# A change to a kernel

A Trainium2 kernel in Tile for eight cores. Each change is traced through the code before it is run; then its result is given, and at the end why.

## The inputs

From the reference program:

~~~python
D_MODEL = 1024
BATCH = 1
SEQ = 1024
DEPTH = 1
CHUNK = 64
HEAD_DIM = 64
A_Q_HEADS = 8
A_KV_HEADS = 2
A_GROUP = A_Q_HEADS // A_KV_HEADS
A_WINDOW = 128
A_BAND = A_WINDOW // CHUNK
B_HEADS = 8
B_LEFT_CHUNKS = 8
B_BAND = B_LEFT_CHUNKS + 1
B_REL_CLIP = 256
T5_BUCKETS = 32
T5_MAX_DIST = 128
D_FF = 4 * D_MODEL
EPS = 1e-6
SCALE = HEAD_DIM ** -0.5
NEG = -1e30
A_Q_W = A_Q_HEADS * HEAD_DIM
A_KV_W = A_KV_HEADS * HEAD_DIM
B_W = B_HEADS * HEAD_DIM
MIX_W = A_Q_W + B_W
IN_W = A_Q_W + 2 * A_KV_W + 3 * B_W
kernel_name = "hybrid_swa_sink_chunked_relbias_block"
_drawn_inputs = setup_float32
def setup_float32(seed: int = 0) -> dict:
    key = jax.random.key(0)
    ks = jax.random.split(key, 14)
    f32 = jnp.float32
    nrm = lambda k, shp, sc: jax.random.normal(k, shp, f32) * sc
    return {
        "x": nrm(ks[0], (BATCH, SEQ, D_MODEL), 1.0),
        "w_in": nrm(ks[1], (DEPTH, D_MODEL, IN_W), D_MODEL ** -0.5),
        "b_in": nrm(ks[2], (DEPTH, IN_W), 0.02),
        "w_out": nrm(ks[3], (DEPTH, MIX_W, D_MODEL), MIX_W ** -0.5),
        "sinks": nrm(ks[4], (DEPTH, A_Q_HEADS), 0.5),
        "t5_bias": nrm(ks[5], (T5_BUCKETS, A_Q_HEADS), 0.2),
        "rel_table": nrm(ks[6], (DEPTH, 2 * B_REL_CLIP + 1, B_HEADS), 0.2),
        "g_pre_mix": 1.0 + nrm(ks[7], (DEPTH, D_MODEL), 0.05),
        "g_post_mix": 1.0 + nrm(ks[8], (DEPTH, D_MODEL), 0.05),
        "g_pre_mlp": 1.0 + nrm(ks[9], (DEPTH, D_MODEL), 0.05),
        "g_post_mlp": 1.0 + nrm(ks[10], (DEPTH, D_MODEL), 0.05),
        "w_up": nrm(ks[11], (DEPTH, D_MODEL, D_FF), D_MODEL ** -0.5),
        "w_down": nrm(ks[12], (DEPTH, D_FF, D_MODEL), D_FF ** -0.5),
    }
def setup_float32(seed=0):
    import zlib
    import numpy as np
    out = dict(_drawn_inputs(seed))
    spreads = {}
    factors = {'sinks': 8.0}
    for name, (base, spread) in spreads.items():
        noise = np.random.default_rng([zlib.crc32(name.encode()), seed]).standard_normal(out[name].shape)
        drawn = base * np.exp(spread * noise) if base else spread * noise
        out[name] = __import__('jax').numpy.asarray(drawn.astype(out[name].dtype))
    for name, factor in factors.items():
        out[name] = (out[name] * factor).astype(out[name].dtype)
    return out
def setup_inputs():
    return {k: jnp.asarray(v).astype(jnp.bfloat16) for k, v in setup_float32(0).items()}
~~~

## The kernel

This version passes the check below. Lines that stand in the diff are not repeated here, as marked.

~~~python
from contextlib import ExitStack
import numpy as np
import ml_dtypes
import concourse.bass as bass
from concourse import mybir
from concourse.libnrt import PhysicalAddress, get_fabric
F32 = mybir.dt.float32
BF = mybir.dt.bfloat16
ACT = mybir.ActivationFunctionType
ALU = mybir.AluOpType
AX = ("core_a", "core_b", "hbm")
P = 128
NT = 8
# ... lines 14 to 35 stand in the diff
        "sinks": (None, AX),
        "t5_bias": (None, AX),
        "rel_table": (None, None, AX),
    }
def _t5_onehot():
    starts = [0, 1, 2, 3, 4, 5, 6, 7, 8, 12, 16, 23, 32, 46, 64, 91]
    m = np.zeros((32, 448), np.float32)
    for i in range(319):
        rel = i - 191
        n = abs(rel)
        b = max(j for j in range(16) if starts[j] <= n)
        m[b + (16 if rel > 0 else 0), i] = 1.0
    m[10, 320:448] = 1.0
    return m.astype(ml_dtypes.bfloat16)
def _dst(arm, rank):
    base = arm.logical - arm.logical % 8
    n0 = arm.pa.phys - arm.pa.phys % 8
    for k in range(n0, n0 + 8):
        pa = PhysicalAddress.from_phys(k, node_id=arm.pa.node_id)
        if pa.to_logical() == base + rank:
            mask = get_fabric().get_dma_mask(arm.pa.rid, int(arm.pa.se_id), pa.rid, int(pa.se_id))
            return dict(pid=pa.pnc, routing_id=pa.rid, dma_engine_mask=mask)
    raise AssertionError
def _fused(arm, sem, pairs):
    far_mask, far, near = 0, [], []
    for rank, src, dst in pairs:
        d = _dst(arm, rank)
        end = bass.Dst(dst, rid=d["routing_id"], pnc=d["pid"], write_sem=sem.sem)
        if d["dma_engine_mask"] == 0xFFFF:
            near.append(([src], [end]))
        else:
            far_mask = d["dma_engine_mask"]
            far.append(([src], [end]))
    return [bass.RemoteDMATransfer(dma_engine_mask=far_mask, pieces=far),
            bass.RemoteDMATransfer(dma_engine_mask=0xFFFF ^ far_mask, pieces=near)]
def kernel(tc, ins, outs):
    nc = tc.nc
    x, w_in, b_in, w_out = ins["x"], ins["w_in"], ins["b_in"], ins["w_out"]
    w_up, w_down = ins["w_up"], ins["w_down"]
    out = outs[0]
    PSUM = bass.MemoryType.PSUM
    with tc.manual_schedule(), ExitStack() as es:
        cst = es.enter_context(tc.tile_pool(name="cst", bufs=1))
        wts = es.enter_context(tc.tile_pool(name="wts", bufs=1))
        dram = es.enter_context(tc.tile_pool(name="dram", bufs=1, space=bass.MemoryType.DRAM))
        mix_recv = [cst.tile([P, 8, 64], BF, name=f"mix_recv{s}") for s in range(2)]
        c1 = ExitStack()
        cc = c1.enter_context(tc.collective(
            replica_groups=[list(range(8))], shared_outs=[m[:] for m in mix_recv], sems=2))
        x_sb = wts.tile([P, NT, 1024], BF, name="x_sb")
        w_out_sb = wts.tile([P, 8, 1024], BF, name="w_out_sb")
        w_up_sb = wts.tile([P, 8, 4096], BF, name="w_up_sb")
        w_dn_a = wts.tile([P, 16, 1024], BF, name="w_dn_a")
        st = es.enter_context(tc.tile_pool(name="st", bufs=1))
        ea = ExitStack()
        att = ea.enter_context(tc.tile_pool(name="att", bufs=1))
        wk = ea.enter_context(tc.tile_pool(name="wk", bufs=2))
        chain = []
        SYNC = mybir.DependencyInfo(mybir.DependencyClass.Sync, mybir.DependencyReason.DATA)
        def load(dst, src, window=4):
            d = nc.sync.dma_start(out=dst, in_=src)
            if len(chain) >= window:
                tc.add_manual_dep(d.ins, chain[-window].ins.name, SYNC, reason="load window")
            chain.append(d)
        t5c = cst.tile([32, 1], BF, name="t5c")
        oneh = cst.tile([32, 448], BF, name="oneh")
        idf_d = nc.inline_tensor(np.concatenate(
            [np.eye(P, dtype=np.float32), np.eye(P, dtype=np.float32)[::-1]], 1).astype(ml_dtypes.bfloat16), name="idf_c")
        oneh_d = nc.inline_tensor(_t5_onehot(), name="oneh_c")
        idf = cst.tile([P, 2 * P], BF, name="idf")
        ident, flip = idf[:, 0:P], idf[:, P:2 * P]
        xr = x[0, :, :].rearrange("(t p) d -> p t d", p=P)
        grow = cst.tile([16, P + 1], BF, name="grow")
        nc.vector.memset(grow[:], 0.0)
        grow2 = cst.tile([16, P], BF, name="grow2")
        rel = ins["rel_table"]
# ... lines 112 to 135 stand in the diff
        load(grow[9:11, 64:128], bi[1280:2304].rearrange("(a c) -> a c", a=2)[:, bass.ds(c_q, 64)], 7)
        for a in range(2):
            load(w_sb[:, :, a * 64:(a + 1) * 64], wir[:, :, bass.ds(c_q + a * 768, 64)], 7)
        pa_ = padB[:, :]
        load(TR[:, 0:384], bass.AP(pa_.tensor, pa_.offset + 1, [[1, P], [1, 384]]), 7)
# ... lines 141 to 160 stand in the diff
        KT = att.tile([P, 1024], BF, name="KT")
        V = att.tile([P, NT, P], BF, name="V")
        mixT = [att.tile([P, 4 * P], BF, name=f"mixT{s}") for s in range(2)]
        scs = [att.tile([P, 897], F32, name=f"sc{i}") for i in range(2)]
        pps = [att.tile([P, 897], BF, name=f"pp{i}") for i in range(2)]
        xss = [att.tile([P, 1024], BF, name=f"xs{i}") for i in range(2)]
        pTs = [att.tile([P, 7, P], BF, name=f"pT{i}") for i in range(2)]
        obs = [att.tile([P, P], BF, name=f"ob{i}") for i in range(2)]
        e_sb = att.tile([1, 320], BF, name="e_sb")
        x_own = att.tile([P, 1024], BF, name="x_own")
        ss = cst.tile([P, NT], F32, name="ss")
        rs0 = cst.tile([P, NT], F32, name="rs0")
        gv = cst.tile([P, 16], F32, name="gv")
        gv2 = cst.tile([P, 16], F32, name="gv2")
        bq8 = cst.tile([P, 1], F32, name="bq8")
        bvb = cst.tile([P, P], BF, name="bvb")
        nsnk = cst.tile([P, 1], F32, name="nsnk")
        TB = cst.tile([P, 640], BF, name="TB")
# ... lines 179 to 193 stand in the diff
            load(TR[:, 384:576], bass.AP(ea_.tensor, ea_.offset, [[1, P], [1, 192]]), 7)
            for t in range(4, NT):
                load(x_sb[:, t, :], xr[:, t, :], 6)
            wo = w_out[0, :, :].rearrange("(b r p) d -> b p r d", b=2, p=64)
            wu = w_up[0, :, :].rearrange("(k p) f -> p k f", p=P)
            for b in range(2):
                for r in range(0, 8, 2):
                    load(w_out_sb[b * 64:(b + 1) * 64, r:r + 2, :], wo[b][:, r:r + 2, :])
            for a in range(2):
                load(x_own[a * 64:(a + 1) * 64, :], x[0, bass.ds(pid * 64 + a * 512, 64), :])
            for i, g in enumerate(("g_post_mix", "g_pre_mlp")):
                load(grow2[i * 8:(i + 1) * 8, :], ins[g][0, :].rearrange("(k p) -> k p", p=P))
            for g in range(4):
                for k in range(8):
                    load(w_up_sb[:, k, g * 1024:(g + 1) * 1024], wu[:, k, g * 1024:(g + 1) * 1024])
            for k in range(16):
# ... lines 210 to 236 stand in the diff
            nc.vector.tensor_copy(TB[:, 0:256], TB[:, 256:257].broadcast_to([P, 256]))
# ... lines 238 to 244 stand in the diff
            nc.vector.memset(TA[0:64, 128:192], NEG)
            nc.vector.memset(TA[64:128, 0:64], NEG)
            for i in range(2):
                nc.vector.tensor_copy(scs[i][:, 896:897], nsnk[:])
        def mem():
            nc.gpsimd.memset(QA[64:128, :], 0.0)
            nc.gpsimd.memset(QB[0:64, :], 0.0)
            for i in range(2):
                nc.gpsimd.memset(pps[i][:, 640:704], 0.0)
        def wq(k):
            nc.vector.tensor_scalar(w_sb[:, k, 0:128], w_sb[:, k, 0:128], gv[:, k:k + 1], None, ALU.mult)
        def wk_(k):
            if k < 5:
                nc.vector.tensor_scalar(w_sb[:, k, 128:384], w_sb[:, k, 128:384], gv[:, k:k + 1], None, ALU.mult)
            else:
                nc.scalar.activation(w_sb[:, k, 128:384], w_sb[:, k, 128:384], ACT.Copy, scale=gv[:, k:k + 1])
        def sq(t):
            junk = wk.tile([P, 1024], BF, name="junk", bufs=1)
            nc.scalar.activation(junk[:], x_sb[:, t, :], ACT.Square, accum_out=ss[:, t:t + 1])
        def rs(t):
            nc.vector.tensor_scalar(rs0[:, t:t + 1], ss[:, t:t + 1], 1.0 / 1024, EPS, ALU.mult, ALU.add)
# ... lines 266 to 282 stand in the diff
        def Qe(g):
            sl, pq = slice(g * 256, (g + 1) * 256), keep["Q", g]
# ... lines 285 to 298 stand in the diff
                    nc.tensor.matmul(keep["V", g][:, i * P:(i + 1) * P], xT[:, k, t * P:(t + 1) * P],
                                     w_sb[:, k, 256:384], start=k == 0, stop=k == 7)
        def Ve(g):
            nc.vector.tensor_tensor(V[:, 2 * g:2 * g + 2, :], keep["V", g].rearrange("p (i c) -> p i c", i=2),
                                    bvb[:].unsqueeze(1).broadcast_to([P, 2, P]), ALU.add)
        def S_(t):
# ... lines 305 to 311 stand in the diff
            a0 = 704 if t > 0 else 768
            nc.tensor.matmul(S[:, a0:896], QA[:, tok], KT[:, t * P - (768 - a0):(t + 1) * P], start=True, stop=True)
# ... lines 314 to 320 stand in the diff
            nc.vector.tensor_tensor_reduce(sc[:, a0:896], S[:, a0:896], TA[:, a0 - 704:192], -1.0, nsnk[:],
                                           ALU.add, ALU.min, nm[:, 1:2])
            keep["M", t] = (sc, nm)
# ... lines 324 to 330 stand in the diff
                                 accum_out=r[:, 1:2])
            keep["E", t] = (pp, r)
# ... lines 333 to 344 stand in the diff
                nc.vector.tensor_copy(pT[:, 4, :], tp[:, 4, :])
                nc.vector.tensor_copy(pT[:, 6, :], tp[:, 6, :])
            rr = wk.tile([P, 2], F32, name="rr", bufs=4)
            nc.vector.reciprocal(rr[:], keep["E", t][1][:])
            keep["pT", t] = (pT, rr)
# ... lines 350 to 356 stand in the diff
            for j in range(5 - nk, 5):
# ... lines 358 to 364 stand in the diff
            nc.scalar.activation(keep["ob", t][:, 64:128], keep["po", t][:, 64:128], ACT.Copy,
                                 scale=keep["pT", t][1][:, 0:1])
        def OT(t):
            nc.tensor.transpose(keep["po", t][:, 128:192].bitcast(BF), keep["ob", t][:], ident)
        def MX(t):
            nc.vector.tensor_copy(mixT[t // 4][:, (t % 4) * P:(t % 4 + 1) * P],
                                  keep["po", t][:, 128:192].bitcast(BF))
        def send(s):
            for arm in tc.SwitchCoreId([mybir.EngineType.Pool], n=128):
                me = arm.logical % 8
                cc.remote_dma_fused(_fused(arm, cc.sems[s], [
                    (r, mixT[s][:, r * 64:(r + 1) * 64], mix_recv[s][:, me, :]) for r in range(8)]))
            cc.wait_inc(cc.sems[s], 64, acquire=[mix_recv[s][:]])
# ... lines 378 to 384 stand in the diff
            nc.vector.tensor_copy(xoT[:], keep["xo"].rearrange("p (k q) -> p k q", k=8))
        def bcol(c):
            return gv2[:, c:c + 8].unsqueeze(2).broadcast_to([P, 8, 64])
        x1s = [st.tile([P, 8, 64], F32, name=f"x1_{s}") for s in range(2)]
# ... lines 389 to 429 stand in the diff
            mp = es.enter_context(tc.tile_pool(name="mp", bufs=1))
            late["mp"] = mp
# ... lines 432 to 446 stand in the diff
                    nc.tensor.matmul(u[:, f, :], w_up_sb[:, k, c:c + P], hT[s][:, k, :], start=k == 0, stop=k == 7)
        def rl(s, g):
            nc.scalar.activation(keep["ur", s, g][:], keep["u", s, g], ACT.Relu)
# ... lines 450 to 478 stand in the diff
                num[name[:-1]](int(name[-1]))
            elif name[:-1] in strm:
# ... lines 481 to 511 stand in the diff
~~~

## The check

Each version is built for the chip and then run in the instruction-level simulator with its race detector on. The run must end, and the outputs must be finite and agree with the reference within bounds. A version can fail by a data race, a semaphore race, a deadlock, NaN or inf, wrong values, a read of memory that it has not written, or a refusal by the build. The simulator fills memory that was never written with NaN and refuses most reads of bytes that still belong to an earlier tile. Tile gives a tile its slot at its first write; tiles of one tag take their slots in the order in which the code first writes them, while other ready work may be reordered; a deadlock over slots is found when the kernel is built. The race detector takes semaphore waits and drains, with what follows from them, as order. Queue order serves between TensorE's matmuls and transposes, except in the row-tile case below; on another engine it does not order a compute instruction's write after an earlier compute instruction's read, whatever the distance. It also counts as data races, when nothing orders them, two engines on one PSUM bank and 32-partition quadrant, reads included; two matmuls from different row tiles of one tiling mode into one bank and quadrant; and two Pool instructions in which different Q7 cores both read or both write the same 16 partitions, the cores being counted from each operand's start partition. A wait on an engine's compute instruction covers its earlier compute instructions. Most reads of SBUF or PSUM bytes last written under another tensor's name are refused, padding included.

## Change 1, to the kernel above

~~~diff
--- before.py
+++ after.py
@@ -14,22 +14,23 @@
 EPS = 1e-6
 NEG = -1e30
 SEQ = """
-sq0 sq1 rs0 pw0 emm:psb0 xs0:xs0 sq2 rs1 ecp nT0:psb1 extA bvm:po0 ev0 sq3 gT:po1 pw1 rs2 gcp bvc
-pw2 xs1:xs1 mem rs3 wq7 nT1:psb0 wq0 wq2 wq5 wq4 wq6 tbm:psb1 wq1 ev1 tbc pw3 wq3 xs2:xs0 Qm0:psa0
-xs3:xs1 wk6 wk2 wk5 wk1 wk4 nT2:psb0 wk0 wk7 wk3 nT3:psb1 Qe0 ev2 Km0:psa1 ev3 sq4 tam:psb0 Vm1:psa0
-Ke0 tac sq6 rs4 pw4 S1:S0 Ve1 Qm1:psa1 sq7 xs4:xs0 M1:sc0 nT4:psb1 sq5 rs6 rs7 pw6 S0:S1 ev4
-Km1:psa0 pw7 E1:pp0 xs6:xs1 rs5 M0:sc1 nT6:psb0 pw5 Ke1 xs7:xs0 PT1:psb1 E0:pp1 Vm0:psa0 xs5:xs1
-PE1:pT0 Qe1 ev6 nT5:psb1 Ve0 S3:S0 ev5 PV1:po1 S2:S1 OA1:ob0 M3:sc0 OB1 PT0:psb0 Qm2:psa1 PE0:pT1
-E3:pp0 M2:sc1 Vm2:psa0 Qe2 PV0:po0 PT3:psb1 Ve2 xoT:psb0 OA0:ob1 PE3:pT0 E2:pp1 OT1 Km2:psa0 xoc MX1
-OB0 PT2:psb1 Ke2 g2T:po1 OT0 PE2:pT1 nT7:psb0 g2c MX0 S5:S0 ev7 PV2:po1 PV3:po0 OA2:ob0 M5:sc0
-Qm3:psa1 OB2 OA3:ob1 OB3 OT2 E5:pp0 Km3:psa0 MX2 OT3 S4:S1 Ke3 MX3 sendA Qe3 PT5:psb1 M4:sc1
-Vm3:psa0 PE5:pT1 E4:pp1 S6:S0 Ve3 PV5:po1 M6:sc0 S7:S1 OA5:ob0 PT4:psb0 OB5 OT5 M7:sc1 soA E6:pp0
-PE4:pT0 E7:pp1 MX5 PT6:psb1 ygA sq1A PV4:po0 PE6:pT1 PT7:psb0 OA4:ob1 OB4 ss1A PE7:pT0 OT4 PV6:po1
-OA6:ob0 MX4 ts1A OB6 PV7:po0 pw1_A OT6 OA7:ob1 MX6 OB7 dg1A OT7 rb1A MX7 re1A sendB re2A sq2A cpA
-ss2A ts2A pw2_A x1gA dg2A soB rb2A sq1B ygB hoA ss1B ts1B upA0:u0 pw1_B dg1B rb1B rlA0 upA3:u1 re1B
-usA0 re2B sq2B upA1:u0 rlA3 cpB usA3 x1gB ss2B rlA1 upA2:u1 ts2B pw2_B usA1 dg2B rb2B rlA2 hoB usA2
-upB3:u0 upB0:u1 rlB3 usB3 upB1:u0 rlB0 usB0 upB2:u1 rlB1 usB1 rlB2 usB2 dn0 dn1 dn2 dn3 dn4 dn5 dn6
-dn7
+sq0 sq1 rs0 pw0 xs0:xs0 sq3 emm:b0 rs1 pw1 bvm:b1 ecp nT0:b2 mem bvc sq2 xs1:xs1 gT:b3 rs3 ev0
+nT1:b0 gcp rs2 wq7 wq5 tbm:b1 ev1 pw2 wq0 wq4 pw3 xs2:xs0 wq1 extA nT2:b2 wq2 xs3:xs1 wq3 nT3:b3 wq6
+ev2 Qm0:b0 ev3 wk5 wk6 wk1 wk2 wk7 tam:b2 wk3 Qm1:b3 wk4 tac Qe0 wk0 sq5 tbc Km0:b2 sq4 rs5 Vm1:b0
+pw5 xs5:xs0 Ke0 Km1:b1 rs4 Ve1 sq6 pw4 xs4:xs1 S1:S0 Ke1 rs6 nT4:b2 M1:sc0 pw6 Qe1 nT5:b0 xs6:xs1
+E1:pp0 S2:S1 ev5 nT6:b1 ev4 sq7 S0:S0 PT1:b3 Vm0:b0 ev6 M2:sc1 Vm2:b2 rs7 Ve0 E2:pp1 pw7 M0:sc0
+Qm2:b1 Ve2 E0:pp0 xs7:xs0 PE1:pT0 PT2:b0 Qe2 PT0:b2 PE2:pT1 PV1:b3 S3:S1 OA1:ob0 PE0:pT0 g2T:b1
+PV2:b0 OB1 g2c xoT:b2 M3:sc1 OA2:ob1 OB2 OT1 Km2:b1 MX1 E3:pp1 xoc PV0:b3 OT2 nT7:b2 MX2 Ke2 PT3:b0
+ev7 OA0:ob0 S5:S0 OB0 PE3:pT1 OT0 Vm3:b1 MX0 M5:sc0 PV3:b2 S4:S1 OA3:ob1 Ve3 OB3 Km3:b0 E5:pp0
+M4:sc1 OT3 Qm3:b3 MX3 E4:pp1 sendA PT5:b1 Ke3 PT4:b2 PE5:pT0 Qe3 PE4:pT1 PV5:b0 S7:S0 OA5:ob0 OB5
+PV4:b1 M7:sc0 OT5 S6:S1 OA4:ob1 OB4 soA:b3 M6:sc1 E7:pp0 MX5 E6:pp1 PT7:b2 OT4 PE7:pT0 sq1A PT6:b0
+MX4 PV7:b2 PE6:pT1 ss1A:b1 OA7:ob0 OB7 ts1A ygA PV6:b0 pw1_A OT7 OA6:ob1 MX7 OB6 dg1A OT6 rb1A:b1
+MX6 re1A sendB re2A sq2A cpA ss2A:b3 ts2A pw2_A xtA:b2 x1gA xeA dg2A soB:b0 rb2A:b1 sq1B hoA ss1B:b3
+ygB upA1:u0 ts1B pw1_B dg1B rb1B:b2 rlA1 upA0:u1 re1B usA1 re2B sq2B upA3:u0 rlA0 cpB usA0 x1gB
+ss2B:b1 rlA3 xtB:b0 ts2B pw2_B upA2:u1 xeB usA3 dg2B rb2B:b3 rlA2 dnA0 hoB usA2 upB3:u0 dnA1 rlB3
+usB3 dnA2 upB2:u1 upB1:u0 rlB2 usB2 dnA4 rlB1 usB1 dnA3 upB0:u1 dnA5 rlB0 usB0 dnA6 dnB0:b2:b1 dnA7
+dnB1 fe1A fe0A fq1A fq0A ftA:b0 fsA:b3 f2A dnB5 fmA fpA foA dnB4 fzA dnB2 dnB3 dnB6 dnB7 fe0B fq0B
+fe1B ftB:b0 fq1B f2B fsB:b3 fmB fpB foB fzB
 """.split()
 def input_shard_spec():
     return {
@@ -112,24 +113,27 @@
         padB = dram.tile([1, 512], BF, name="padB")
         r0 = rel[0, 0:1, :]
         TR = cst.tile([P, 576], BF, name="TR")
-        TR = cst.tile([P, 576], BF, name="TR")
-        nc.scalar.dma_start(out=x_sb[:, 0, :], in_=xr[:, 0, :])
-        nc.scalar.dma_start(out=x_sb[:, 1, :], in_=xr[:, 1, :])
-        nc.scalar.dma_start(out=t5c[:], in_=ins["t5_bias"][:, :])
-        nc.scalar.dma_start(out=oneh[:], in_=oneh_d[:, :])
-        nc.gpsimd.dma_start(out=idf[:], in_=idf_d[:, :])
+        mhalf = cst.tile([P, 2], F32, name="mhalf")
+        nc.vector.memset(mhalf[:], -0.5)
+        warm = cst.tile([P, 1], F32, name="warm")
+        w_sb = att.tile([P, 8, 384], BF, name="w_sb")
+        wir = w_in[0, :, :].rearrange("(k p) c -> p k c", p=P)
+        wdst = w_sb[:, :, 128:384].rearrange("p k (a c) -> p k a c", a=2)
+        bi = b_in[0, :]
+        nc.scalar.dma_start(out=x_sb[:, 2, :], in_=xr[:, 2, :])
         nc.gpsimd.dma_start(out=padB[:, 128:512], in_=rel[0, 0:384, :].rearrange("a b -> b a"))
         nc.gpsimd.dma_start(out=padB[0, 0:128].unsqueeze(1), in_=bass.AP(r0.tensor, r0.offset, [[0, 128], [1, 1]]))
         nc.gpsimd.dma_start(out=grow[0:8, 0:P], in_=ins["g_pre_mix"][0, :].rearrange("(k p) -> k p", p=P))
         nc.gpsimd.dma_start(out=grow[10:11, P:P + 1], in_=ins["sinks"][:, :])
-        load(x_sb[:, 2, :], xr[:, 2, :], 7)
+        load(x_sb[:, 0, :], xr[:, 0, :], 7)
+        load(idf[:], idf_d[:, :], 7)
+        load(x_sb[:, 1, :], xr[:, 1, :], 7)
+        nc.scalar.activation(warm[:], mhalf[:, 0:1], ACT.Exp)
+        nc.scalar.dma_start(out=t5c[:], in_=ins["t5_bias"][:, :])
+        nc.scalar.dma_start(out=oneh[:], in_=oneh_d[:, :])
+        nc.scalar.dma_start(out=x_sb[:, 3, :], in_=xr[:, 3, :])
         pid = nc.sync.partition_id()
-        w_sb = att.tile([P, 8, 384], BF, name="w_sb")
-        wir = w_in[0, :, :].rearrange("(k p) c -> p k c", p=P)
         c_q, c_k = pid * 64, (pid // 4) * 64
-        wdst = w_sb[:, :, 128:384].rearrange("p k (a c) -> p k a c", a=2)
-        bi = b_in[0, :]
-        load(x_sb[:, 3, :], xr[:, 3, :], 7)
         load(grow[8:9, 0:P].rearrange("o (a c) -> o a c", a=2),
              bi[0:1536].rearrange("(o a c) -> o a c", o=1, a=2)[:, :, bass.ds(c_q, 64)], 7)
         load(grow[9:11, 0:64], bi[512:768].rearrange("(a c) -> a c", a=2)[:, bass.ds(c_k, 64)], 7)
@@ -141,20 +145,16 @@
         for a in range(2):
             load(wdst[:, :, a, 0:64], wir[:, :, bass.ds(c_k + 512 + a * 128, 64)], 7)
             load(wdst[:, :, a, 64:128], wir[:, :, bass.ds(c_q + 1280 + a * 512, 64)], 7)
-        mhalf = cst.tile([P, 2], F32, name="mhalf")
-        nc.vector.memset(mhalf[:], -0.5)
         onesb = cst.tile([P, 1], BF, name="onesb")
         nc.vector.memset(onesb[:], 1.0)
         onesf = cst.tile([64, P], F32, name="onesf")
         nc.vector.memset(onesf[:], 1.0)
         xoT = cst.tile([P, 8, P], BF, name="xoT")
-        x1T = cst.tile([P, 8, P], BF, name="x1T")
+        x1T = [cst.tile([P, 4, 2, 64], BF, name=f"x1T{s}") for s in range(2)]
         hT = [cst.tile([P, 8, 64], BF, name=f"hT{s}") for s in range(2)]
         ps = es.enter_context(tc.tile_pool(name="ps", bufs=1, space=PSUM))
         SB = [ps.tile([P, 1024], F32, name=f"SB{i}") for i in range(2)]
-        PB = [ps.tile([P, 512], F32, name=f"PB{i}") for i in range(2)]
-        PA = ps.tile([P, 512], F32, name="PA")
-        PO = ps.tile([P, 512], F32, name="PO")
+        B = [ps.tile([P, 512], F32, name=f"B{i}") for i in range(4)]
         xT = att.tile([P, 8, 1024], BF, name="xT")
         QA = att.tile([P, 1024], BF, name="QA")
         QB = att.tile([P, 1024], BF, name="QB")
@@ -179,15 +179,15 @@
         TA = cst.tile([P, 192], BF, name="TA")
         extA = dram.tile([1, 320], BF, name="extA")
         slot = {}
-        def half(i):
-            return PA[:, i * 256:(i + 1) * 256]
-        def pb16(i):
-            return PB[i][:].bitcast(BF)
+        def bank():
+            return B[slot["b"][0]]
+        def bank16():
+            return bank()[:].bitcast(BF)
         def emm():
-            nc.tensor.matmul(PB[slot["psb"]][0:1, 0:320], t5c[:, :], oneh[:, 0:320], start=True, stop=True)
-            keep["e"] = slot["psb"]
+            keep["e"] = bank()
+            nc.tensor.matmul(keep["e"][0:1, 0:320], t5c[:, :], oneh[:, 0:320], start=True, stop=True)
         def ecp():
-            nc.vector.tensor_copy(e_sb[:], PB[keep["e"]][0:1, 0:320])
+            nc.vector.tensor_copy(e_sb[:], keep["e"][0:1, 0:320])
         def ext():
             nc.gpsimd.dma_start(out=extA[:, :], in_=e_sb[:])
             ea_ = extA[:, :]
@@ -210,27 +210,25 @@
                 load(w_dn_a[:, k, :], wd[:, k, :])
         wd = w_down[0, :, :].rearrange("(k p) d -> p k d", p=P)
         keep = {}
-        def po_half(i):
-            return PO[:, i * 256:(i + 1) * 256]
         def gT():
-            keep["g"] = po_half(slot["po"])[:, 0:8].bitcast(BF)
+            keep["g"] = bank()[:, 0:8].bitcast(BF)
             nc.tensor.transpose(keep["g"], grow[:, 0:P], idf[0:16, 0:16])
         def gcp():
             nc.vector.tensor_copy(gv[:], keep["g"])
             nc.vector.tensor_scalar(bq8[:], gv[:, 8:9], 0.125, None, ALU.mult)
         def g2T():
-            keep["g2"] = po_half(slot["po"])[:, 0:8].bitcast(BF)
+            keep["g2"] = bank()[:, 0:8].bitcast(BF)
             nc.tensor.transpose(keep["g2"], grow2[:], idf[0:16, 0:16])
         def g2c():
             nc.vector.tensor_copy(gv2[:], keep["g2"])
         def bvm():
-            keep["bv"] = po_half(slot["po"])
+            keep["bv"] = bank()
             nc.tensor.matmul(keep["bv"][:, 0:P + 1], oneh[0:16, 320:448], grow[:], start=True, stop=True)
         def bvc():
             nc.vector.tensor_copy(bvb[:], keep["bv"][:, 0:P])
             nc.vector.tensor_scalar(nsnk[:], keep["bv"][:, P:P + 1], -1.0, None, ALU.mult)
         def tbm():
-            keep["tb"] = PB[slot["psb"]]
+            keep["tb"] = bank()
             nc.tensor.matmul(keep["tb"][:, 0:384], flip, TR[:, 0:384], start=True, stop=True)
         def tbc():
             nc.vector.tensor_copy(TB[:, 256:640], keep["tb"][:, 0:384])
@@ -238,7 +236,7 @@
             nc.vector.memset(TB[0:64, 576:640], NEG)
             nc.vector.memset(TB[64:128, 0:64], NEG)
         def tam():
-            keep["ta"] = PB[slot["psb"]]
+            keep["ta"] = bank()
             nc.tensor.matmul(keep["ta"][:, 0:192], flip, TR[:, 384:576], start=True, stop=True)
         def tac():
             nc.vector.tensor_copy(TA[:], keep["ta"][:, 0:192])
@@ -266,17 +264,17 @@
         def pw(t):
             nc.gpsimd.tensor_tensor(rs0[:, t:t + 1], rs0[:, t:t + 1], mhalf[:, 0:1], ALU.pow)
         def xs(t):
-            keep["xs", t] = xss[slot["xs"]]
+            keep["xs", t] = xss[slot["xs"][0]]
             nc.vector.tensor_scalar(keep["xs", t][:], x_sb[:, t, :], rs0[:, t:t + 1], None, ALU.mult)
         def nT(t):
-            keep["nT", t] = pb16(slot["psb"])
+            keep["nT", t] = bank16()
             for k in range(8):
                 nc.tensor.transpose(keep["nT", t][:, k * P:(k + 1) * P], keep["xs", t][:, k * P:(k + 1) * P], ident)
         def ev(t):
             nc.vector.tensor_copy(xT[:, :, t * P:(t + 1) * P],
                                   keep["nT", t].rearrange("p (k q) -> p k q", k=8))
         def Qm(g):
-            keep["Q", g] = half(slot["psa"])
+            keep["Q", g] = bank()[:, 0:256]
             for k in range(8):
                 nc.tensor.matmul(keep["Q", g], w_sb[:, k, 0:128], xT[:, k, g * 256:(g + 1) * 256],
                                  start=k == 0, stop=k == 7)
@@ -285,14 +283,14 @@
             nc.scalar.activation(QA[0:64, sl], pq[0:64, :], ACT.Identity, bias=bq8[0:64, :], scale=0.125)
             nc.scalar.activation(QB[64:128, sl], pq[64:128, :], ACT.Identity, bias=bq8[64:128, :], scale=0.125)
         def Km(g):
-            keep["K", g] = half(slot["psa"])
+            keep["K", g] = bank()[:, 0:256]
             for k in range(8):
                 nc.tensor.matmul(keep["K", g], w_sb[:, k, 128:256], xT[:, k, g * 256:(g + 1) * 256],
                                  start=k == 0, stop=k == 7)
         def Ke(g):
             nc.scalar.activation(KT[:, g * 256:(g + 1) * 256], keep["K", g], ACT.Identity, bias=gv[:, 9:10])
         def Vm(g):
-            keep["V", g] = half(slot["psa"])
+            keep["V", g] = bank()[:, 0:256]
             for i in range(2):
                 t = 2 * g + i
                 for k in range(8):
@@ -305,7 +303,7 @@
             nk = min(t + 1, 5)
             o, k0 = (5 - nk) * P, (t - nk + 1) * P
             tok = slice(t * P, (t + 1) * P)
-            S = keep["S", t] = SB[slot["S"]]
+            S = keep["S", t] = SB[slot["S"][0]]
             if o < 512:
                 nc.tensor.matmul(S[:, o:512], QB[:, tok], KT[:, k0:k0 + 512 - o], start=True, stop=True)
             nc.tensor.matmul(S[:, 512:640], QB[:, tok], KT[:, tok], start=True, stop=True)
@@ -314,7 +312,7 @@
             keep["o", t] = (nk, o, a0)
         def M_(t):
             nk, o, a0 = keep["o", t]
-            S, sc = keep["S", t], scs[slot["sc"]]
+            S, sc = keep["S", t], scs[slot["sc"][0]]
             nm = wk.tile([P, 2], F32, name="nm", bufs=4)
             nc.vector.tensor_tensor_reduce(sc[:, o:640], S[:, o:640], TB[:, o:640], -1.0, 1e38,
                                            ALU.add, ALU.min, nm[:, 0:1])
@@ -324,7 +322,7 @@
         def E_(t):
             nk, o, a0 = keep["o", t]
             sc, nm = keep["M", t]
-            pp = pps[slot["pp"]]
+            pp = pps[slot["pp"][0]]
             r = wk.tile([P, 2], F32, name="rsum", bufs=4)
             nc.scalar.activation(pp[:, o:640], sc[:, o:640], ACT.Exp, bias=nm[:, 0:1], scale=-1.0, accum_out=r[:, 0:1])
             nc.scalar.activation(pp[:, a0:897], sc[:, a0:897], ACT.Exp, bias=nm[:, 1:2], scale=-1.0,
@@ -333,12 +331,12 @@
         def PT(t):
             nk, o, a0 = keep["o", t]
             pp = keep["E", t][0]
-            tp = keep["PT", t] = pb16(slot["psb"]).rearrange("p (j q) -> p j q", j=8)
+            tp = keep["PT", t] = bank16().rearrange("p (j q) -> p j q", j=8)
             for j in list(range(5 - nk, 5)) + ([5, 6] if t > 0 else [6]):
                 nc.tensor.transpose(tp[:, j, :], pp[:, j * P:(j + 1) * P], ident)
         def PE_(t):
             nk = keep["o", t][0]
-            tp, pT = keep["PT", t], pTs[slot["pT"]]
+            tp, pT = keep["PT", t], pTs[slot["pT"][0]]
             if t > 0:
                 nc.vector.tensor_copy(pT[:, 5 - nk:7, :], tp[:, 5 - nk:7, :])
             else:
@@ -350,7 +348,7 @@
         def PV(t):
             nk = keep["o", t][0]
             pT = keep["pT", t][0]
-            po = keep["po", t] = po_half(slot["po"])
+            po = keep["po", t] = bank()
             if t > 0:
                 nc.tensor.matmul(po[:, 0:64], pT[:, 5, :], V[:, t - 1, 0:64], start=True, stop=False)
             nc.tensor.matmul(po[:, 0:64], pT[:, 6, :], V[:, t, 0:64], start=t == 0, stop=True)
@@ -358,7 +356,7 @@
                 nc.tensor.matmul(po[:, 64:128], pT[:, j, :], V[:, t - 4 + j, 64:128], start=j == 5 - nk, stop=j == 4)
         def OA(t):
             if "ob" in slot:
-                keep["ob", t] = obs[slot["ob"]]
+                keep["ob", t] = obs[slot["ob"][0]]
             nc.scalar.activation(keep["ob", t][:, 0:64], keep["po", t][:, 0:64], ACT.Copy,
                                  scale=keep["pT", t][1][:, 1:2])
         def OB(t):
@@ -378,7 +376,7 @@
             if s == 1:
                 c1.close()
         def xoT_():
-            keep["xo"] = pb16(slot["psb"])
+            keep["xo"] = bank16()
             for k in range(8):
                 nc.tensor.transpose(keep["xo"][:, k * P:(k + 1) * P], x_own[:, k * P:(k + 1) * P], ident)
         def xoc():
@@ -389,41 +387,47 @@
         sqs = [st.tile([P, 8, 64], BF, name=f"sq_{s}") for s in range(2)]
         rv = [st.tile([64, 2], F32, name=f"rv_{s}") for s in range(2)]
         dgs = [st.tile([64, 64], F32, name=f"dg_{s}") for s in range(2)]
-        yT = PA[:].rearrange("p (m q) -> p m q", m=8)
-        R = PO[:, 192:256]
-        Rb = R.unsqueeze(1).broadcast_to([P, 8, 64])
+        xres = [st.tile([P, 512], BF, name=f"xr{i}") for i in range(2)]
+        def by8(b):
+            return b[:].rearrange("p (m q) -> p m q", m=8)
+        def R(s):
+            return keep["R", s][:, 0:64].unsqueeze(1).broadcast_to([P, 8, 64])
         def so(s):
+            yT = keep["y", s] = by8(bank())
             for m in range(8):
                 for r in range(8):
                     nc.tensor.matmul(yT[:, m, :], w_out_sb[:, r, m * P:(m + 1) * P], mix_recv[s][:, r, :],
                                      start=r == 0, stop=r == 7)
         def sq1(s):
-            nc.scalar.activation(sqs[s][:], yT, ACT.Square)
+            nc.scalar.activation(sqs[s][:], keep["y", s], ACT.Square)
         def yg(s):
-            nc.vector.tensor_tensor(x1s[s][:], yT, bcol(0), ALU.mult)
+            nc.vector.tensor_tensor(x1s[s][:], keep["y", s], bcol(0), ALU.mult)
         def ssx(s):
+            z = keep["z", s] = bank()
             for m in range(8):
-                nc.tensor.matmul(PO[0:64, 448:449], sqs[s][:, m, :], onesb[:], start=m == 0, stop=m == 7)
+                nc.tensor.matmul(z[0:64, 0:1], sqs[s][:, m, :], onesb[:], start=m == 0, stop=m == 7)
         def ts(s, i):
-            nc.vector.tensor_scalar(rv[s][:, i:i + 1], PO[0:64, 448:449], 1.0 / 1024, EPS, ALU.mult, ALU.add)
+            nc.vector.tensor_scalar(rv[s][:, i:i + 1], keep["z", s][0:64, 0:1], 1.0 / 1024, EPS, ALU.mult, ALU.add)
         def pws(s, i):
             nc.gpsimd.tensor_tensor(rv[s][:, i:i + 1], rv[s][:, i:i + 1], mhalf[0:64, 0:1], ALU.pow)
         def dg(s, i):
             nc.vector.tensor_scalar(dgs[s][:], idf[0:64, 0:64], rv[s][:, i:i + 1], None, ALU.mult)
         def rb(s):
-            nc.tensor.matmul(R, onesf[:], dgs[s][:], start=True, stop=True)
+            keep["R", s] = bank()
+            nc.tensor.matmul(keep["R", s][:, 0:64], onesf[:], dgs[s][:], start=True, stop=True)
         def re1(s):
-            nc.vector.tensor_tensor(x1s[s][:], x1s[s][:], Rb, ALU.mult)
+            nc.vector.tensor_tensor(x1s[s][:], x1s[s][:], R(s), ALU.mult)
         def re2(s):
             nc.vector.tensor_tensor(x1s[s][:], x1s[s][:], xoT[:, :, s * 64:(s + 1) * 64], ALU.add)
         def sq2(s):
             nc.scalar.activation(sqs[s][:], x1s[s][:], ACT.Square)
         def cp(s):
-            nc.scalar.copy(x1T[:, :, s * 64:(s + 1) * 64], x1s[s][:])
+            for h in range(2):
+                nc.scalar.copy(x1T[s][:, :, h, :], x1s[s][:, 4 * h:4 * h + 4, :])
         def x1g(s):
             nc.vector.tensor_tensor(x1s[s][:], x1s[s][:], bcol(8), ALU.mult)
         def ho(s):
-            nc.vector.tensor_tensor(hT[s][:], x1s[s][:], Rb, ALU.mult)
+            nc.vector.tensor_tensor(hT[s][:], x1s[s][:], R(s), ALU.mult)
         late = {}
         def open_late():
             ea.close()
@@ -432,15 +436,22 @@
             late["w_dn_b"] = mp.tile([P, 16, 1024], BF, name="w_dn_b")
             for k in range(16, 32):
                 load(late["w_dn_b"][:, k - 16, :], wd[:, k, :])
-            late["gb"] = mp.tile([P, 1024], BF, name="gb")
-            nc.sync.dma_start(out=late["gb"][:], in_=ins["g_post_mlp"][0, :].partition_broadcast(P))
+            late["gb"] = mp.tile([P, 512], BF, name="gb")
+            for a in range(2):
+                nc.sync.dma_start(out=late["gb"][a * 64:(a + 1) * 64, :],
+                                  in_=ins["g_post_mlp"][0, a * 512:(a + 1) * 512].partition_broadcast(64))
+            late["ye"] = [mp.tile([P, 4, 2, 64], BF, name=f"ye{i}") for i in range(2)]
+            late["sq"] = [mp.tile([P, 8, 64], BF, name=f"fsq{i}") for i in range(2)]
+            late["t2"] = [mp.tile([P, 512], F32, name=f"t2_{i}") for i in range(2)]
+            late["ob"] = [mp.tile([P, 512], BF, name=f"obf{i}") for i in range(2)]
+            late["r3"] = [mp.tile([P, 1], F32, name=f"r3_{i}") for i in range(2)]
             late["uT"] = mp.tile([P, 32, P], BF, name="uT")
             late["ur"] = [mp.tile([P, 8, 64], F32, name=f"ur{i}") for i in range(2)]
         def up(s, g):
             if not late:
                 open_late()
-            u = keep["u", s, g] = SB[1][:, slot["u"] * 512:(slot["u"] + 1) * 512].rearrange("p (f q) -> p f q", f=8)
-            keep["ur", s, g] = late["ur"][slot["u"]]
+            u = keep["u", s, g] = SB[1][:, slot["u"][0] * 512:(slot["u"][0] + 1) * 512].rearrange("p (f q) -> p f q", f=8)
+            keep["ur", s, g] = late["ur"][slot["u"][0]]
             for f in range(8):
                 for k in range(8):
                     c = (g * 8 + f) * P
@@ -450,29 +461,79 @@
         def us(s, g):
             ur = keep["ur", s, g]
             nc.vector.tensor_tensor(late["uT"][:, g * 8:(g + 1) * 8, s * 64:(s + 1) * 64], ur[:], ur[:], ALU.mult)
-        y2 = SB[0]
-        x1t = pb16(0)
-        def dn(c):
+        def dn(s, c):
             if c == 0:
-                for k in range(8):
-                    nc.tensor.transpose(x1t[:, k * P:(k + 1) * P], x1T[:, k, :], ident)
-            ks = range(4 * c, 4 * c + 4)
-            for k, n in ([(k, n) for k in ks for n in range(2)] if c < 7 else [(k, n) for n in range(2) for k in ks]):
+                keep["d", s] = [SB[0][:, 0:512], SB[0][:, 512:1024]] if s == 0 else [B[i][:] for i in slot["b"]]
+                keep["d", s] = [d[:, 0:256].rearrange("p (m q) -> p m q", m=4) for d in keep["d", s]]
+            if s == 0 or c < 6:
+                ks, ms = range(4 * c, 4 * c + 4), range(8)
+            else:
+                ks, ms = range(24, 32), range(4 * (c - 6), 4 * (c - 5))
+            for k in ks:
                 w = w_dn_a[:, k, :] if k < 16 else late["w_dn_b"][:, k - 16, :]
-                nc.tensor.matmul(y2[:, n * 512:(n + 1) * 512], late["uT"][:, k, :], w[:, n * 512:(n + 1) * 512],
-                                 start=k == 0, stop=k == 31)
+                for m in ms:
+                    nc.tensor.matmul(keep["d", s][m // 4][:, m % 4, :], w[:, m * P:(m + 1) * P],
+                                     late["uT"][:, k, s * 64:(s + 1) * 64],
+                                     start=k == 0 and m % 4 == 0, stop=k == 31, skip_group_check=True)
+        def xt(s):
+            keep["xt", s] = bank()[:].bitcast(BF)[:, 0:512]
+            for j in range(4):
+                nc.tensor.transpose(keep["xt", s][:, j * P:(j + 1) * P], x1T[s][:, j, :, :].rearrange("p h q -> p (h q)"), ident)
+        def xe(s):
+            nc.scalar.copy(xres[s][:], keep["xt", s])
+        def fe(s, h):
+            nc.vector.tensor_copy(late["ye"][s][:, :, h, :], keep["d", s][h])
+        def fq(s, h):
+            sl = slice(4 * h, 4 * h + 4)
+            nc.scalar.activation(late["sq"][s][:, sl, :], late["ye"][s][:, :, h, :], ACT.Square)
+        def ft(s):
+            keep["ft", s] = bank()[:].bitcast(BF)[:, 0:512]
+            for j in range(4):
+                nc.tensor.transpose(keep["ft", s][:, j * P:(j + 1) * P], late["ye"][s][:, j, :, :].rearrange("p h q -> p (h q)"), ident)
+        def fs(s):
+            z = keep["fs", s] = bank()
+            for m in range(8):
+                for h in range(2):
+                    nc.tensor.matmul(z[h * 64:(h + 1) * 64, 0:1], late["sq"][s][:, m, :], onesb[:],
+                                     start=m == 0, stop=m == 7)
+        def f2(s):
+            nc.vector.tensor_tensor(late["t2"][s][:], keep["ft", s], late["gb"][:], ALU.mult)
+        def fm(s):
+            nc.vector.tensor_scalar(late["r3"][s][:], keep["fs", s][:, 0:1], 1.0 / 1024, EPS, ALU.mult, ALU.add)
+        def fp(s):
+            nc.gpsimd.tensor_tensor(late["r3"][s][:], late["r3"][s][:], mhalf[:, 0:1], ALU.pow)
+        def fo(s):
+            nc.vector.scalar_tensor_tensor(late["ob"][s][:], late["t2"][s][:], late["r3"][s][:], xres[s][:],
+                                           ALU.mult, ALU.add)
+        gather = x_sb[:].rearrange("p t (s c) -> p s t c", s=2)
+        def fz(s):
+            if "cc" not in late:
+                late["cc"] = es.enter_context(tc.collective(
+                    replica_groups=[list(range(8))], shared_outs=[x_sb[:]], sems=2))
+            c = late["cc"]
+            for arm in tc.SwitchCoreId([mybir.EngineType.Pool], n=128):
+                me = arm.logical % 8
+                c.remote_dma(gather[:, s, me, :], late["ob"][s][:], remote_sem=c.sems[s], **_dst(arm, 0))
+                if me == 0:
+                    c.wait_inc(c.sems[s], 96, acquire=[gather[:, s, :, :]])
+            outr = out[0, :, :].rearrange("(s r q) (h c) -> s h q r c", s=2, q=64, h=2)
+            for h, eng in ((0, nc.sync), (1, nc.scalar)):
+                eng.dma_start(out=outr[s, h], in_=gather[h * 64:(h + 1) * 64, s, :, :])
         one = dict(emm=emm, ecp=ecp, extA=ext, gT=gT, gcp=gcp, g2T=g2T, g2c=g2c, bvm=bvm, bvc=bvc, tbm=tbm, tbc=tbc,
                    tam=tam, tac=tac, mem=mem, xoT=xoT_, xoc=xoc, sendA=lambda: send(0), sendB=lambda: send(1))
+        fin = dict(xt=xt, xe=xe, fe0=lambda s: fe(s, 0), fe1=lambda s: fe(s, 1), fq0=lambda s: fq(s, 0),
+                   fq1=lambda s: fq(s, 1), ft=ft, fs=fs, f2=f2, fm=fm, fp=fp, fo=fo, fz=fz)
         num = dict(sq=sq, rs=rs, pw=pw, xs=xs, nT=nT, ev=ev, wq=wq, wk=wk_, Qm=Qm, Qe=Qe, Km=Km, Ke=Ke, Vm=Vm, Ve=Ve,
-                   S=S_, M=M_, E=E_, PT=PT, PE=PE_, PV=PV, OA=OA, OB=OB, OT=OT, MX=MX, dn=dn)
+                   S=S_, M=M_, E=E_, PT=PT, PE=PE_, PV=PV, OA=OA, OB=OB, OT=OT, MX=MX)
         strm = dict(so=so, sq1=sq1, yg=yg, ss1=ssx, ts1=lambda s: ts(s, 0), pw1_=lambda s: pws(s, 0),
                     dg1=lambda s: dg(s, 0), rb1=rb, re1=re1, re2=re2, sq2=sq2, cp=cp, x1g=x1g, ss2=ssx,
-                    ts2=lambda s: ts(s, 1), pw2_=lambda s: pws(s, 1), dg2=lambda s: dg(s, 1), rb2=rb, ho=ho)
-        mlp = dict(up=up, rl=rl, us=us)
+                    ts2=lambda s: ts(s, 1), pw2_=lambda s: pws(s, 1), dg2=lambda s: dg(s, 1), rb2=rb, ho=ho, **fin)
+        mlp = dict(up=up, rl=rl, us=us, dn=dn)
         for item in SEQ:
             name, *slots = item.split(":")
             slot.clear()
-            slot.update({a[:-1]: int(a[-1]) for a in slots})
+            for a in slots:
+                slot.setdefault(a[:-1], []).append(int(a[-1]))
             if name in one:
                 one[name]()
             elif name[:-1] in num:
@@ -481,31 +542,3 @@
                 strm[name[:-1]]("AB".index(name[-1]))
             else:
                 mlp[name[:-2]]("AB".index(name[-2]), int(name[-1]))
-        gather = x_sb
-        mp, gb = late["mp"], late["gb"]
-        cc = es.enter_context(tc.collective(
-            replica_groups=[list(range(8))], shared_outs=[gather[:]], sems=2))
-        t2 = mp.tile([P, 1024], F32, name="t2")
-        junk = mp.tile([P, 512], BF, name="junk2")
-        s3 = mp.tile([P, 2], F32, name="s3")
-        ob2 = mp.tile([P, 2, 512], BF, name="ob2")
-        H = [slice(0, 512), slice(512, 1024)]
-        for n in range(2):
-            nc.scalar.activation(junk[:], y2[:, H[n]], ACT.Square, accum_out=s3[:, n:n + 1])
-            nc.vector.tensor_tensor(t2[:, H[n]], y2[:, H[n]], gb[:, H[n]], ALU.mult)
-            if n == 0:
-                nc.vector.tensor_scalar(s3[:, 0:1], s3[:, 0:1], 1.0 / 1024, EPS, ALU.mult, ALU.add)
-        r3 = mp.tile([P, 1], F32, name="r3")
-        nc.vector.scalar_tensor_tensor(r3[:], s3[:, 1:2], 1.0 / 1024, s3[:, 0:1], ALU.mult, ALU.add)
-        nc.gpsimd.tensor_tensor(r3[:], r3[:], mhalf[:, 0:1], ALU.pow)
-        for n in range(2):
-            nc.vector.scalar_tensor_tensor(ob2[:, n, :], t2[:, H[n]], r3[:], x1t[:, H[n]], ALU.mult, ALU.add)
-        for n in range(2):
-            for arm in tc.SwitchCoreId([mybir.EngineType.Pool], n=128):
-                me = arm.logical % 8
-                cc.remote_dma(gather[:, me, H[n]], ob2[:, n, :], remote_sem=cc.sems[n], **_dst(arm, 0))
-                if me == 0:
-                    cc.wait_inc(cc.sems[n], 96, acquire=[gather[:, :, H[n]]])
-            outr = out[0, :, :].rearrange("(a r q) d -> a q r d", a=2, q=64)
-            for a, eng in ((0, nc.sync), (1, nc.scalar)):
-                eng.dma_start(out=outr[a][:, :, H[n]], in_=gather[a * 64:(a + 1) * 64, :, H[n]])
~~~

### Trace

1. The hunks in order.
 - SEQ: a new order; slots become `b0`..`b3`; dn splits into dnA/dnB; new xt, xe, fe, fq, ft, fs, f2, fm, fp, fo, fz.
 - Loads: `mhalf`, `w_sb`, `wir` move up; a `warm` Exp is added; x tiles change queues.
 - PSUM: PB, PA, PO become `B[0..3]`, one bank each; SB0 and SB1 keep two banks each.
 - `bank()` replaces the half-bank helpers in the attention stages.
 - so, ss, rb, R take their own bank; `x1T` becomes two tiles [P,4,2,64].
 - late: `gb` [P,512], ye, sq, t2, ob, r3.
 - down projection: output transposed, accumulated per stream.
 - tail: fz per stream replaces the closing block.

2. PSUM size. SB is 2 × 4 KiB and B is 4 × 2 KiB, 16 KiB per partition, exactly the eight banks. No excess.

3. Do early items find their data? `emm:b0` reads t5c and oneh, loaded on scalar. `bvm:b1` reads oneh and grow; grow is memset, then filled. `ecp` follows emm. `mem` writes QA, QB, pps before Qe0. `gT:b3` reads grow. `extA` follows ecp; it loads TR[:,384:576], read by `tam` later. `sq0` reads x_sb tile 0. `warm` is written by the Exp from mhalf, which is memset before. `att` is opened before `w_sb`; `keep` is defined before any item runs. All have a producer.

4. Banks reused while a reader is outstanding? Tile orders a new write after earlier readers of the same tile, provided program order places the reader first. Walk of B: b0 emm, ecp; nT1, ev1; Qm0, Qe0; Vm1:b0 after Qe0, Ve1 before nT5:b0, ev5 before Vm0:b0, Ve0 before PT2:b0, PE2 before PV2:b0. PV2's bank holds OA2, OB2, OT2, MX2; next b0 user is PT3:b0, after MX2. PE3 then Km3:b0, Ke3. But PE3 precedes Km3, and Ke3 precedes PV5:b0; between Km3 and PV5 no b0. PV5: OT5, MX5 precede PT6:b0; PE6 precedes PV6:b0; MX6 precedes soB:b0.
 b1: bvm, bvc; tbm:b1, then `Km1:b1` after tbc. Ke1 precedes nT6:b1; ev6 precedes Qm2:b1; Qe2 precedes g2T:b1; g2c precedes Km2:b1; Ke2 precedes Vm3:b1; Ve3 precedes PT5:b1; PE5 precedes PV4:b1; MX4 precedes ss1A:b1; ts1A precedes rb1A:b1.
 b2: nT0, ev0; nT2, ev2; tam, tac; Km0, Ke0; nT4, ev4; Vm2, Ve2; PT0, PE0; xoT, xoc; nT7, ev7; PV3, MX3; PT4, PE4; PT7, PE7; PV7, MX7; xtA.
 b3: gT, gcp; nT3, ev3; Qm1, Qe1; PT1, PE1; PV1, MX1; PV0, MX0; Qm3, Qe3; soA. Each closes before its successor.

5. b3 after soA: sq1A and ygA precede ss2A:b3; ts2A precedes ss1B:b3. b1: rb1A is read by re1A and, by the second use, `ho` reads keep["R",0], reset by `rb2A:b1`. rb2A comes after re1A; hoA is before the next b1 writer, ss2B:b1. b0: soB's y is read by sq1B and ygB, then xtB:b0. b2: xtA:b2, xeA; rb1B:b2, re1B. rb2B:b3 is after ts1B; hoB after it. `dnB0:b2:b1`: re1B and ts2B precede. ftA:b0 follows xeB. fsA:b3 follows hoB. ftB:b0 follows f2A; fsB:b3 follows fmA. No bank is lost.

6. S and u. Last S users: S6:S1, M6. upA1:u0 takes SB[1][:,0:512], after M6. u0 and u1: upA1 u0, upA0 u1; rlA1 precedes upA3:u0; rlA0 precedes upA2:u1; rlA3 precedes upB3:u0; rlA2 precedes upB2:u1; rlB3 precedes upB1:u0; rlB2 precedes upB0:u1. `ur`: usA1 precedes rlA3, usA0 precedes rlA2, usA3 precedes rlB3, usA2 precedes rlB2, usB3 precedes rlB1, usB2 precedes rlB0. dnA uses SB[0], last read by M7.

7. Are late chunks ready? dnA0 reads uT k 0..3, which upA0/usA0 writes (f 0..7). dnA1 k 4..7. dnA2,3 need usA1; dnA4,5 need usA2 (k 16..23); dnA6,7 need usA3. usA2 precedes dnA0. For B, dnB0 comes after usB0, all four done. Good.

8. Does order preserve the accumulation? A: dnA0, 1, 2, 4, 3, 5, 6, 7. dnA6 with s=0: condition `s == 0 or c < 6` takes A to plain ranges, then? Read literally, s==0 uses range(4c,4c+4) and all m for c up to 7. For s==1, c 6 does k 24..31 with m 0..3; c 7 the same with m 4..7. For A, dnA7 holds k=31, last in order, so stop comes last. A sequence covers 0..31. For B: dnB0, 1, 5, 4, 2, 3, 6, 7; 0..23 then two halves. fe1A sits after dnA7.

9. has_written: `start=k == 0 and m % 4 == 0`. On k=0, m=0 clears the bank bits and writes columns 0..63. m=1 without start overwrites columns 64..127, whose bits are clear. m=4 is the other bank. With M=128 the clear spans all four quadrants. The Trainium skill's PSUM page states this idiom for disjoint columns. k=0 comes first in both streams. Could the scheduler reorder? `manual_schedule` holds code order.

10. Does dnA interleave with other groups in SB[0]? Only those. dnB is in B[2], B[1], unused by others from dnB0 on. `keep["d",1]` index 0 is B2, 1 is B1; fe0B reads after dnB6 (m 0..3). fe0B is listed after dnB7.

11. Layouts. ye [P,4,2,64]: index (j,h,q) with m=4h+j. ft transposes [128, h·64+q] into partition h*64+q, column j*128+p: feature 512h+128j+p. gb half a is g[a*512:...]: match. x1T uses the same, m=4h+j, and cp writes x1s[4h..4h+4] at [:, :, h, :]. Out is BF, in is BF. fq writes sq[4h..], fs sums over m into partitions h*64..: both halves get the full sum, matching r3 at [P,1]. The two h groups in one bank start at different column tiles, so quadrants 0-1 and 2-3: independent zero regions; interleaved starts at m=0 each clear only their own quadrants. Both are M=64 column tiles with K=128, same row tile, so no bank conflict.

12. cp timing. x1s after re2 is the residual; cp reads before x1g overwrites: `cpA ... x1gA`, `cpB x1gB`. Correct. xtA after cpA.

13. fo operands: t2, r3, xres all SBUF, start 0. f2: keep["ft"] PSUM plus SBUF gb. Legal. fe writes bf16 SBUF from PSUM; the sum uses rounded ye, within tolerance.

14. fz: gather is x_sb as [P, s, t, c], x_sb[:, t, s*512+c]. Does `"p t (s c) -> p s t c"` suit a remote destination [P,512]? gather[:, s, me, :] is contiguous. Output row: s, r, q; x_own row is a*512 + pid*64 + q, with a=s: rows s*512+r*64+q; `(s r q)` agrees; columns h*512+c agree.

15. Collective entry inside fz: the first fzA enters `tc.collective` after `c1.close()` in sendB, so collectives do not nest. Entry is at fzA while dnB continues; x_sb readers (xs7, sq) finished long before. What of remote senders writing core 0's x_sb before its readers end? Entry gives the readiness as the old block did at its end; x_sb has no later reader than xs7. Semaphores: 8 senders; wait 96 as in the removed block, split 2 by stream instead of by column half, same size [P,512] bf16. Two sems, one each.

16. wait_inc only on core 0, as before, then the output DMAs run from every core's own gather; on other cores gather[:, 0] still holds x_sb, written locally under that name. Does shared_outs or the acquire with a 4-D rearranged view pose trouble? acquire gather[:, s, :, :] covers disjoint 512-column pieces as gather[:, :, H[n]] did.

17. open_late: `ea.close()` frees att while mp takes its place; last att use is OT6/MX6, sendB reading mixT, all before upA1. mp size: 32 + 1 + 2 + 2 + 4 + 2 + 8 + 4 KiB, about 55 KiB; before: 32+2+8+4+4+1+2 = 53 KiB. att with wk is larger (xT 16, w_sb 6, xss 4 and so on, some 53 KiB, plus wk). wts holds 16+16+64+32=128 KiB; cst grows by little; st gains xres 2 KiB. cst: mix_recv 2, xoT 2, x1T 2, hT 2, TR 1.1, TB 1.25, oneh 0.9, idf 0.5, others: about 13 KiB; st x1s 4, sqs 2, xres 2, dgs 0.5: 8.5. Sum 128+13+8.5+55 = 204.5 of about 208 KiB, so bytes are due.

18. In bytes. wts 131072. mp: w_dn_b 32768, gb 1024, ye 2048, fsq 2048, t2 4096, obf 2048, r3 8 (64 if padded), uT 8192, ur 4096: 56384 padded. cst: mix_recv 2048, t5c 2, oneh 896, idf 512, grow 258, grow2 256, TR 1152, mhalf 8, warm 4, onesb 2, onesf 512, xoT 2048, x1T 2048, hT 2048, ss 32, rs0 32, gv and gv2 128, bq8 4, bvb 256, nsnk 4, TB 1280, TA 384: about 13914, some 14300 padded. st: 4096+2048+16+512+2048 = 8720. Total about 210476 against about 212,800 (about 208 KiB): fits by some 2.3 KB. att+wk: w_sb 6144, xT 16384, QA, QB, KT 6144, V 2048, mixT 2048, scs 7176, pps 3588, xss 4096, pTs 3584, obs 512, e_sb 640, x_own 2048, junk 2048 and small ones: 56460, some 56700 padded. Sum near 210800. att held the same set before, with only xres, warm new.

19. Pool: `fp` pow on [P,1] is one Pool op on r3, then fo on Vector waits. fpA reads r3 in place, same cores. fine. E ops read sc column 896, nsnk, set in tac before M1. `gv` before wq: gcp precedes wq7.

20. wq0 ordering against Qm0: all eight wq (7,5,0,4,1,2,3,6) precede Qm0. wk 5,6,1,2,7,3,4,0 precede Km0. Qm0 needs ev0, ev1; Qm1 needs ev3; Vm1 ev3; Km1 ev3. Qm2 needs ev4, ev5; Vm2 too. Km3 and Vm3 need ev7, present. S2 before Km2? S2 uses KT tokens 0..2*128+127, which is Ke1 (256..511): present. S3 likewise; S5 follows Ke2, S4 too, Qe2. S7 and S6 follow Ke3 and Qe3. PV1 needs Ve0; PV3 Ve1; PV5 Ve2; PV7 Ve3.

21. sc reuse: M1:sc0, M2:sc1, M0:sc0 after E1; M3:sc1 after E2; M5:sc0 after E0; M4:sc1 after E3; M7:sc0 after E5; M6:sc1 after E4. pp: E1 pp0, E2 pp1, E0:pp0 after PT1; E3:pp1 after PT2; E5:pp0 after PT0; E4:pp1 after PT3; E7:pp0 after PT5; E6:pp1 after PT4. With t=0, pp columns 640..704 stay zero from mem while 704..768 are not read. S0:S0 after M1; fine. rsum and nm have four bufs, and rr: reuse distance is four allocations, r of E1 read by PE1, before E5; OA/OB of rr(1) precede PE5.

22. Forecast: no fault is established. The riskiest access is the shared-bank accumulation in dn, closed by `start=k == 0 and m % 4 == 0` with k=0 issued first. A residual doubt is the SBUF margin of about 2 KB and the second collective entered mid-stream. The change is expected to pass.

Verdict before the run: it passes the check (chance of passing: 70 in 100).

### Result

The version passed the check.

## Why change 1 passed

A near version read memory that it had not written, or went out of bounds:

~~~text
concourse.bass_interp.WorkerFailure: Worker process crashed during simulation: 1 (exit code 1), 2 (exit code 1), 3 (exit code 1), 4 (exit code 1), 5 (exit code 1), 6 (exit code 1), 7 (exit code 1), 8 (exit code 1)
Worker 1 raised RuntimeError: Attempt to read data for sbuf tensor KT_179 (id: 31) accessed memory that's partially uninitialized
(The other workers' errors are in this exception's `raised`, and on stderr.)
~~~

From that version to this one:

~~~diff
--- before.py
+++ after.py
@@ -15,21 +15,21 @@
 NEG = -1e30
 SEQ = """
-sq0 sq1 rs0 pw0 xs0:xs0 sq2 emm:b0 rs1 pw1 bvm:b1 ecp nT0:b2 mem bvc sq3 xs1:xs1 gT:b3 ev0 nT1:b0
-rs3 gcp rs2 wq7 wq6 tbm:b1 ev1 extA tbc pw3 pw2 wq2 wq5 wq3 xs2:xs0 wq4 nT2:b2 wq1 wq0 xs3:xs1 wk6
-Qm0:b3 wk0 wk5 wk2 wk3 wk1 wk7 wk4 ev2 sq4 tam:b0 Km0:b1 tac Qe0 rs4 nT3:b2 pw4 sq6 Vm0:b0 ev3
-xs4:xs0 sq7 Vm1:b3 rs6 Ve0 pw6 xs6:xs1 sq5 nT4:b2 rs7 Ve1 pw7 nT6:b0 ev4 Ke0 Qm1:b3 ev6 rs5 xs7:xs0
-pw5 S0:S0 Qe1 S1:S1 M0:sc0 nT7:b2 M1:sc1 E0:pp0 Km1:b1 ev7 E1:pp1 PT0:b0 xs5:xs1 Qm3:b3 PE0:pT0 Ke1
-S2:S0 Qe3 xoT:b2 M2:sc0 nT5:b0 xoc E2:pp0 g2T:b1 PT1:b3 S3:S1 g2c PE1:pT1 PV0:b2 Km3:b1 ev5 OA0:ob0
-OB0 M3:sc1 PV1:b3 Ke3 PT2:b0 OA1:ob1 OT0 S6:S0 PE2:pT0 OB1 E3:pp1 OT1 Km2:b1 MX0 MX1 M6:sc0 PV2:b0
-Ke2 PT3:b2 OA2:ob0 S7:S1 E6:pp0 PE3:pT1 Qm2:b3 M7:sc1 OB2 PT6:b1 Qe2 PV3:b2 PE6:pT0 OT2 E7:pp1 S4:S0
-MX2 S5:S1 M4:sc0 Vm2:b3 OA3:ob1 OB3 M5:sc1 E4:pp0 PT7:b1 OT3 Vm3:b0 PE7:pT1 E5:pp1 Ve2 PT4:b1 MX3
-Ve3 sendA PV6:b3 PV7:b2 OA6:ob0 PE4:pT0 PT5:b0 OB6 OA7:ob1 OT6 OB7 PV4:b1 PE5:pT1 OT7 OA4:ob0 OB4
-MX6 PV5:b0 MX7 OT4 OA5:ob1 MX4 OB5 OT5 MX5 soA:b3 sendB sq1A ss1A:b2 ygA soB:b1 ts1A pw1_A dg1A
-rb1A:b0 sq1B re1A ss1B:b3 ygB ts1B re2A pw1_B dg1B sq2A rb1B:b2 re1B cpA ss2A:b0 ts2A re2B pw2_A
-xtA:b1 xeA x1gA sq2B dg2A rb2A:b3 cpB hoA ss2B:b2 ts2B xtB:b0 x1gB pw2_B upA3:u0 xeB dg2B rb2B:b1
-rlA3 upA1:u1 hoB usA3 upB3:u0 rlA1 usA1 upB0:u1 rlB3 usB3 upB2:u0 rlB0 usB0 dnB0:b3:b2 rlB2 usB2
-upA2:u1 upB1:u0 rlA2 usA2 dnB4 rlB1 usB1 dnB1 dnB2 dnB5 dnB3 upA0:u1 dnB6 rlA0 usA0 dnB7 fe0B fq0B
-dnA0 fe1B fq1B fsB:b0 ftB:b1 fmB fpB dnA5 f2B foB dnA3 fzB dnA2 dnA1 dnA4 dnA6 dnA7 fe1A fe0A fq1A
-ftA:b0 fq0A f2A fsA:b1 fmA fpA foA fzA
+sq0 sq1 rs0 pw0 xs0:xs0 sq3 emm:b0 rs1 pw1 bvm:b1 ecp nT0:b2 mem bvc sq2 xs1:xs1 gT:b3 rs3 ev0
+nT1:b0 gcp rs2 wq7 wq5 tbm:b1 ev1 pw2 wq0 wq4 pw3 xs2:xs0 wq1 extA nT2:b2 wq2 xs3:xs1 wq3 nT3:b3 wq6
+ev2 Qm0:b0 ev3 wk5 wk6 wk1 wk2 wk7 tam:b2 wk3 Qm1:b3 wk4 tac Qe0 wk0 sq5 tbc Km0:b2 sq4 rs5 Vm1:b0
+pw5 xs5:xs0 Ke0 Km1:b1 rs4 Ve1 sq6 pw4 xs4:xs1 S1:S0 Ke1 rs6 nT4:b2 M1:sc0 pw6 Qe1 nT5:b0 xs6:xs1
+E1:pp0 S2:S1 ev5 nT6:b1 ev4 sq7 S0:S0 PT1:b3 Vm0:b0 ev6 M2:sc1 Vm2:b2 rs7 Ve0 E2:pp1 pw7 M0:sc0
+Qm2:b1 Ve2 E0:pp0 xs7:xs0 PE1:pT0 PT2:b0 Qe2 PT0:b2 PE2:pT1 PV1:b3 S3:S1 OA1:ob0 PE0:pT0 g2T:b1
+PV2:b0 OB1 g2c xoT:b2 M3:sc1 OA2:ob1 OB2 OT1 Km2:b1 MX1 E3:pp1 xoc PV0:b3 OT2 nT7:b2 MX2 Ke2 PT3:b0
+ev7 OA0:ob0 S5:S0 OB0 PE3:pT1 OT0 Vm3:b1 MX0 M5:sc0 PV3:b2 S4:S1 OA3:ob1 Ve3 OB3 Km3:b0 E5:pp0
+M4:sc1 OT3 Qm3:b3 MX3 E4:pp1 sendA PT5:b1 Ke3 PT4:b2 PE5:pT0 Qe3 PE4:pT1 PV5:b0 S7:S0 OA5:ob0 OB5
+PV4:b1 M7:sc0 OT5 S6:S1 OA4:ob1 OB4 soA:b3 M6:sc1 E7:pp0 MX5 E6:pp1 PT7:b2 OT4 PE7:pT0 sq1A PT6:b0
+MX4 PV7:b2 PE6:pT1 ss1A:b1 OA7:ob0 OB7 ts1A ygA PV6:b0 pw1_A OT7 OA6:ob1 MX7 OB6 dg1A OT6 rb1A:b1
+MX6 re1A sendB re2A sq2A cpA ss2A:b3 ts2A pw2_A xtA:b2 x1gA xeA dg2A soB:b0 rb2A:b1 sq1B hoA ss1B:b3
+ygB upA1:u0 ts1B pw1_B dg1B rb1B:b2 rlA1 upA0:u1 re1B usA1 re2B sq2B upA3:u0 rlA0 cpB usA0 x1gB
+ss2B:b1 rlA3 xtB:b0 ts2B pw2_B upA2:u1 xeB usA3 dg2B rb2B:b3 rlA2 dnA0 hoB usA2 upB3:u0 dnA1 rlB3
+usB3 dnA2 upB2:u1 upB1:u0 rlB2 usB2 dnA4 rlB1 usB1 dnA3 upB0:u1 dnA5 rlB0 usB0 dnA6 dnB0:b2:b1 dnA7
+dnB1 fe1A fe0A fq1A fq0A ftA:b0 fsA:b3 f2A dnB5 fmA fpA foA dnB4 fzA dnB2 dnB3 dnB6 dnB7 fe0B fq0B
+fe1B ftB:b0 fq1B f2B fsB:b3 fmB fpB foB fzB
 """.split()
 def input_shard_spec():
~~~

The change reorders the whole schedule, so it could most easily have broken where a score matmul runs before the evacuation that fills its keys. `Ke` writes `KT[:, g * 256:(g + 1) * 256]`. `S_(t)` reads up to five key tiles, from `k0 = (t - nk + 1) * P`.

For t=6, nk is 5 and k0 is 256. The first matmul reads `KT[:, k0:k0 + 512 - o]`, columns 256 to 767, and the other two reach column 895. S6 therefore needs Ke1, Ke2 and Ke3.

The near version issues `Ke3 PT2:b0 OA1:ob1 OT0 S6:S0`, and `Ke2` only later, after `Km2:b1` and `M6:sc0`. Columns 512 to 767 are then unwritten. That matches "sbuf tensor KT_179 ... partially uninitialized". The message names only the tensor, but the printed order settles the reader: only `S_` reads `KT`, and every other S in that order has its Ke before it.

The passing order has `Ke2` before `S5:S0` and `S4:S1`, and `Ke3` before `S7:S0` and `S6:S1`. Ke0 stands before S1, and Ke1 before S2 and S0.

The rule is the check's own: most reads of memory the version has not written fail, a score matmul's among them. Tile can order a read only after a write that the code has already issued. The pass says nothing about the chip.

The trace in hindsight. Step 20 decided it: it checked S2 to S7 against their Ke, "S5 follows Ke2, S4 too", and "S7 and S6 follow Ke3 and Qe3". Since S6 comes after S5, this gives S6 its Ke2, the pair the near version broke.

Step 7 is false in "usA2 precedes dnA0": the order is `rlA2 dnA0 hoB usA2`, so usA2 follows dnA0. It still precedes dnA4, the first A chunk that needs k 16 to 23.

Step 9's "`manual_schedule` holds code order" and step 15's readiness at the second collective's entry rest on unprinted builder behaviour. The pass settles, for this check, the doubts about the space margin and the second collective.

To carry over. When a software-pipelined item order is rewritten, compute for each score matmul the full key range its band reads, and check that every evacuation writing part of that range stands earlier in the list.
